# A change to a kernel

A Trainium2 kernel in Tile for eight cores. Each change is traced through the code before it is run; then its result is given, and at the end why.

## The inputs

From the reference program:

~~~python
D_MODEL = 1024
BATCH = 1
SEQ = 512
DEPTH = 2
CONV_WIDTH = D_MODEL
CONV_K = 3
HEAD_DIM = 64
V_HEAD_DIM = 2 * HEAD_DIM
N_DIFF_HEADS = D_MODEL // V_HEAD_DIM
QK_WIDTH = N_DIFF_HEADS * 2 * HEAD_DIM
ATTN_WIDTH = N_DIFF_HEADS * V_HEAD_DIM
ROT_DIM = HEAD_DIM // 4
ROPE_THETA = 500000.0
Q_BLOCK = 128
D_FF = ((8 * D_MODEL // 3 + 255) // 256) * 256
NORM_EPS = 1e-6
N_BRANCHES = 2
IN_WIDTH = 3 * CONV_WIDTH + 2 * QK_WIDTH + ATTN_WIDTH + N_BRANCHES * D_MODEL
kernel_name = "hybrid_gated_conv_diffattn_macaron_encoder"
_drawn_inputs = setup_float32
def setup_float32(seed: int = 0) -> dict:
    key = jax.random.key(0)
    ks = jax.random.split(key, 14)
    nrm = jax.random.normal
    D = D_MODEL
    return {
        "x": nrm(ks[0], (BATCH, SEQ, D), jnp.float32),
        "w_in": nrm(ks[1], (DEPTH, D, IN_WIDTH), jnp.float32) * D ** -0.5,
        "b_gate": nrm(ks[2], (DEPTH, N_BRANCHES * D), jnp.float32) * 0.01,
        "conv_w": nrm(ks[3], (DEPTH, CONV_K, CONV_WIDTH), jnp.float32) * CONV_K ** -0.5,
        "w_conv_out": nrm(ks[4], (DEPTH, CONV_WIDTH, D), jnp.float32) * CONV_WIDTH ** -0.5,
        "w_attn_out": nrm(ks[5], (DEPTH, ATTN_WIDTH, D), jnp.float32) * ATTN_WIDTH ** -0.5,
        "lam_vec": nrm(ks[6], (DEPTH, 4, HEAD_DIM), jnp.float32) * 0.1,
        "subln_w": 1.0 + 0.02 * nrm(ks[7], (DEPTH, V_HEAD_DIM), jnp.float32),
        "w_o": nrm(ks[8], (DEPTH, D, D), jnp.float32) * D ** -0.5,
        "ffn1_w13": nrm(ks[9], (DEPTH, D, 2 * D_FF), jnp.float32) * D ** -0.5,
        "ffn1_w2": nrm(ks[10], (DEPTH, D_FF, D), jnp.float32) * D_FF ** -0.5,
        "ffn2_w13": nrm(ks[11], (DEPTH, D, 2 * D_FF), jnp.float32) * D ** -0.5,
        "ffn2_w2": nrm(ks[12], (DEPTH, D_FF, D), jnp.float32) * D_FF ** -0.5,
        "norm_w": 1.0 + 0.02 * nrm(ks[13], (DEPTH, 6, D), jnp.float32),
    }
def setup_float32(seed=0):
    import zlib
    import numpy as np
    out = dict(_drawn_inputs(seed))
    spreads = {}
    factors = {'b_gate': 8.0, 'subln_w': 3.994}
    for name, (base, spread) in spreads.items():
        noise = np.random.default_rng([zlib.crc32(name.encode()), seed]).standard_normal(out[name].shape)
        drawn = base * np.exp(spread * noise) if base else spread * noise
        out[name] = __import__('jax').numpy.asarray(drawn.astype(out[name].dtype))
    for name, factor in factors.items():
        out[name] = (out[name] * factor).astype(out[name].dtype)
    return out
def setup_inputs():
    return {k: jnp.asarray(v).astype(jnp.bfloat16) for k, v in setup_float32(0).items()}
~~~

## The kernel

This version passes the check below. Parts that the changes do not touch are left out, as marked.

~~~python
import math
import ml_dtypes
import numpy as np
import concourse.bass as bass
from concourse import mybir
from concourse.masks import make_identity
BF = mybir.dt.bfloat16
F32 = mybir.dt.float32
I32 = mybir.dt.int32
ALU = mybir.AluOpType
ACTF = mybir.ActivationFunctionType
AX = mybir.AxisListType
SEQ, D, DEPTH, NK = 512, 1024, 2, 8
DFF, FS = 2816, 352
FBLK = [(0, 128), (128, 128), (256, 96)]
EPS = 1e-6
GROUPS = [list(range(8))]
CLAMP = 43.0
def input_shard_spec():
    ax = ("core_a", "core_b", "hbm")
    return {
        "x": (None, ax, None),
        "conv_w": (None, None, ax),
    }
# ... lines 25 to 43 left out
    def __init__(self, count=1):
        self.count, self.t = count, 0.0
class Stream:
    def __init__(self, gen, prio, at):
        self.gen, self.prio, self.base, self.fin, self.req, self.done = gen, prio, at, at, None, Event()
class Order:
    LAT = 0.13
    def __init__(self, locks):
        self.free = {"pe": 0.0, "act": 0.0, "dve": 0.0, "pool": 0.0, "dma": 0.0}
        self.locks, self.streams, self.cur, self.now = dict(locks), [], None, 0.0
        self.hold = 0
    def spawn(self, gen, prio):
        st = Stream(gen, prio, self.cur.fin if self.cur else 0.0)
        self.streams.append(st)
        return st
    def release(self, lock, n=1):
        self.locks[lock] += n
    def signal(self, ev):
        ev.count -= 1
        ev.t = max(ev.t, self.cur.fin)
    def advance(self, st):
        self.cur = st
        try:
            st.req = next(st.gen)
            if st.req[0] == "op":
                _, eng, cost, dep, prio = st.req
                if dep:
                    st.base = st.fin
        except StopIteration:
            self.signal(st.done)
            self.streams.remove(st)
    def run(self):
        while self.streams:
            best = None
            moved = False
            for st in sorted(self.streams, key=lambda q: q.prio):
                if st.req is None:
# ... lines 81 to 84 left out
                if k == "t":
                    st.fin = max(st.fin, st.base) + st.req[1]
                elif k == "wait":
                    if st.req[1].count > 0:
                        continue
                    st.fin = max(st.fin, st.req[1].t + st.req[2])
                elif k == "clear":
                    if self.hold:
                        continue
                    st.fin = max(st.fin, self.now)
                elif k == "acq":
                    if self.locks[st.req[1]] < st.req[2] + (st.req[3] if len(st.req) > 3 else 0):
                        continue
                    self.locks[st.req[1]] -= st.req[2]
                    st.fin = max(st.fin, self.now)
                else:
                    start = max(st.base, self.free[st.req[1]])
                    pr = st.prio if st.req[4] is None else st.req[4]
                    if best is None or (start, pr) < best[0]:
                        best = ((start, pr), st)
                    continue
                st.req = None
                moved = True
                break
            if moved:
                continue
            assert best is not None, "streams wait for each other"
            (start, _), st = best
            _, eng, cost, _, _ = st.req
# ... lines 114 to 118 left out
def op(eng, cost, dep=True, prio=None):
    return ("op", eng, cost, dep, prio)
def kernel(tc, ins, outs):
    nc = tc.nc
    V, S, T, G, SY = nc.vector, nc.scalar, nc.tensor, nc.gpsimd, nc.sync
# ... lines 124 to 127 left out
    with es:
        cp = es.enter_context(tc.sbuf_pool(name="const", bufs=1))
        wp = es.enter_context(tc.sbuf_pool(name="weights", bufs=1))
        sp = es.enter_context(tc.sbuf_pool(name="work", bufs=2))
        hp = es.enter_context(tc.sbuf_pool(name="xch", bufs=1))
        pp = es.enter_context(tc.psum_pool(name="psum", bufs=1))
        S.preload_act_table_set("natural_log_exp_and_others")
        xin = cp.tile([128, 2, 256], BF, name="xin")
        for h, q in enumerate((SY, S)):
            q.dma_start(out=xin[:, h], in_=ins["x"][0, 32 * h:32 * h + 32, :].rearrange("t (g c) -> g t c", g=4))
        nrm = cp.tile([96, 128], BF, name="nrm")
        S.dma_start(out=nrm[:], in_=ins["norm_w"][:, :, :].rearrange("l i (c p) -> (l i c) p", p=128))
        ident_t = cp.tile([128, 128], BF, name="ident")
        make_identity(nc, ident_t[:])
        ident = ident_t[:]
        ones_t = cp.tile([128, 128], BF, name="ones")
        V.memset(ones_t[:], 1.0 / 1024)
        ones = ones_t[:]
        blk = cp.tile([128, 128], F32, name="blk")
        rows = cp.tile([128, 32], F32, name="rows")
        V.tensor_reduce(rows[:], ident.rearrange("p (g t) -> p t g", t=32), axis=AX.X, op=ALU.add)
        V.tensor_scalar(blk[:].rearrange("p (g t) -> p g t", t=32), rows[:].unsqueeze(1).to_broadcast([128, 4, 32]), 1.0 / 1024, None, op0=ALU.mult)
        vecs = cp.tile([12, 128], BF, name="vecs")
        pid = SY.partition_id()
        quad = T.partition_id() & 3
        lamv = cp.tile([128, DEPTH * 4 * 64], BF, name="lamv")
        wtm = cp.tile([128, 256], BF, name="wtm")
        tab = cp.tile([128, 128 + 2 * SEQ], BF, name="tab")
        perm, tabc, tabs = tab[:, 0:128], tab[:, 128:128 + SEQ], tab[:, 128 + SEQ:128 + 2 * SEQ]
        od = Order({"mm": 8, "z0": 2, "z1": 2, "qt": 3})
        past, pace = [], []
        def mm(*args, **kw):
            past.append((od.now, T.matmul(*args, **kw)))
        def load(dst, src, after=None):
            d = SY.dma_start(out=dst, in_=src)
            if after is not None:
                tc.add_manual_dep(d.ins, after.ins.name, mybir.DependencyInfo(mybir.DependencyClass.Sync, mybir.DependencyReason.DATA), reason="pace weight loads")
                return
            while len(past) > 1 and past[1][0] <= od.now - 1.2:
                past.pop(0)
            if past:
                tc.add_manual_dep(d.ins, past[0][1].ins.name, mybir.DependencyInfo(mybir.DependencyClass.Sync, mybir.DependencyReason.DATA), reason="pace weight loads")
        class Ffn:
            def __init__(self, nm, l):
                self.nm, self.l = nm, l
                self.w13, self.w13s, self.got2, self.used = [], [], Event(), Event(2)
                self.got13, self.got13s = ([[Event(), Event()] for _ in range(4)] for _ in range(2))
                self.quarter = not (nm == "ffn2" and l == DEPTH - 1)
            def load(self):
                src = ins[self.nm + "_w13"]
                first = self.l == 0 and self.nm == "ffn1"
                base = (pid & 4) * 96 + 2048
                if self.quarter:
                    self.w13 = [wp.tile([128, 2, 2, 256], BF, name="w13_%d" % kk, tag="w13_%d" % kk, bufs=2) for kk in range(4)]
                self.w13s = [wp.tile([128, 2, 2, 384], BF, name="w13s%d" % kk, tag="w13s%d" % kk, bufs=1) for kk in range(4)]
                for n in range(8 if self.quarter else 0):
                    kk, gu = (n % 4, n // 4) if first else (n // 2, n % 2)
                    if first and n == 5:
                        yield "wait", started[0], 0.0
                    if not first:
                        yield "clear",
                    yield op("dma", 0.42, False)
                    load(self.w13[kk][:, :, gu, :], src[self.l, kk * 256:(kk + 1) * 256, bass.ds(pid * 256 + gu * DFF, 256)].rearrange("(k p) n -> p k n", p=128), pace[0] if first and n >= 5 else None)
                    od.signal(self.got13[kk][gu])
                if first:
                    yield "wait", started[1], 0.0
                w = 384 if self.quarter else FS
                for n in range(8):
                    kk, gu = n // 2, n % 2
                    yield "clear",
                    yield op("dma", 0.62, False)
                    load(self.w13s[kk][:, :, gu, 0:w], src[self.l, kk * 256:(kk + 1) * 256, bass.ds((base if self.quarter else pid * FS) + gu * DFF, w)].rearrange("(k p) n -> p k n", p=128))
                    od.signal(self.got13s[kk][gu])
                self.w2 = wp.tile([128, 5, D], BF, name="w2", tag="w2", bufs=1)
                src = ins[self.nm + "_w2"]
                for b in range(5 if self.quarter else 3):
                    if self.quarter:
                        m, o = 128, (pid * 256 + 128 * b if b < 2 else base + 128 * (b - 2))
                    else:
                        m, o = FBLK[b][1], pid * FS + FBLK[b][0]
                    yield "clear",
                    yield op("dma", 0.8, False)
                    load(self.w2[0:m, b, :], src[self.l, bass.ds(o, m), :])
                od.signal(self.got2)
        class Zw:
            def __init__(self, l):
                self.l, self.w, self.got, self.used = l, {}, [Event() for _ in range(7)], Event(2)
            def load(self):
                for s in (3, 4, 5, 2, 1, 0, 6):
                    n = 256 if s == 6 else 128
                    self.w[s] = wp.tile([128, 8, n], BF, name="wz%d" % s, tag="wz%d" % s, bufs=1)
                    for a in range(2):
                        yield "clear",
                        yield op("dma", 0.78, False)
                        load(self.w[s][:, 4 * a:4 * a + 4, :], ins["w_in"][self.l, 512 * a:512 * a + 512, bass.ds(pid * n + s * D, n)].rearrange("(k p) n -> p k n", p=128))
                    od.signal(self.got[s])
        class Wo:
            def __init__(self, l):
                self.l, self.w, self.got, self.used = l, [], [Event() for _ in range(3)], Event(2)
            def load(self):
                for i, nm in enumerate(("w_conv_out", "w_attn_out", "w_o")):
                    w = wp.tile([128, 8, D], BF, name=nm, tag=nm, bufs=1)
                    for q in range(8):
                        yield "clear",
                        yield op("dma", 0.82, False)
                        load(w[:, q, :], ins[nm][self.l, q * 128:q * 128 + 128, :])
                    self.w.append(w)
                    od.signal(self.got[i])
        def loader():
            prev = {}
            for l in range(DEPTH):
                for key in ("f1", "z", "o", "f2"):
                    if key == "f2":
                        yield "wait", sts[l]["sent0"], 0.0
                    if l:
                        yield "wait", W[key, l - 1].used, 0.0
                        yield "wait", settled[l - 1], 0.0
                    yield from W[key, l].load()
        hT = [[hp.tile([128, 8, 4, 32], BF, name="hT%d%d" % (h, a)) for a in range(2)] for h in range(2)]
        rs = [[hp.tile([128, 8, 4, 32], BF, name="rs%d%d" % (h, a)) for a in range(2)] for h in range(2)]
        pkc = hp.tile([128, 8, 2, 32], BF, name="pkc")
        pkg = [hp.tile([128, 8, 2, 32], BF, name="pkg%d" % h) for h in range(2)]
        at = [hp.tile([128, 8, 32], BF, name="at%d" % h) for h in range(2)]
        fin = [hp.tile([128, 8, 256], BF, name="fin%d" % h) for h in range(2)]
# ... lines 252 to 254 left out
        slots = iter(cc.sems)
        def xchg(dst, src, cost, **pat):
            od.hold += 1
            yield op("dma", cost, True, 0)
            od.hold -= 1
            s = next(slots)
            inc = cc.remote_dma_broadcast_einops(dst, src, remote_sem=s, **pat)
            cc.wait_inc(s, inc, acquire=[dst])
            yield "t", 0.8
        def ps(tag, shape, dt=F32):
            return pp.tile(shape, dt, name="ps_" + tag, tag=tag, bufs=8)
        lam_init = [0.8 - 0.6 * math.exp(-0.3 * l) for l in range(DEPTH)]
        def late_constants():
            yield "t", 9.0
            yield op("dma", 0.2)
            SY.dma_start(out=vecs[0:6, :], in_=ins["conv_w"][:, :, :].rearrange("l k p -> (l k) p"))
            SY.dma_start(out=vecs[6:8, :], in_=ins["subln_w"][:, :])
            for l in range(DEPTH):
                SY.dma_start(out=vecs[8 + 2 * l:10 + 2 * l, :], in_=ins["b_gate"][l, bass.ds(pid * 256, 256)].rearrange("(g p) -> g p", p=128))
            V.tensor_scalar(cvh[:], cv[:], 0.5, None, op0=ALU.mult)
            yield op("dma", 0.9)
            SY.dma_start(out=tab[:], in_=table[:, :])
            for g in range(4):
                yield op("dma", 0.2)
                SY.dma_start(out=wtm[32 * g:32 * g + 32], in_=ins["norm_w"][DEPTH - 1, 5, 256 * g:256 * g + 256].partition_broadcast(32))
            yield op("dma", 0.4)
            SY.dma_start(out=lamv[:], in_=ins["lam_vec"][:, :, :].rearrange("l a d -> (l a d)").partition_broadcast(128))
            yield "t", 4.0
            yield "acq", "mm", 1
            yield op("pe", 0.15)
            pv = ps("mm", [128, 12], BF)
            T.transpose(pv[:], vecs[:], ident[0:12, 0:12])
# ... lines 287 to 290 left out
            lam_prod = cp.tile([128, DEPTH * 2, 64], F32, name="lam_prod")
# ... lines 292 to 294 left out
            lam_s = cp.tile([128, DEPTH * 2], F32, name="lam_s")
            yield op("dve", 0.3)
            V.tensor_reduce(lam_s[:], lam_prod[:], axis=AX.X, op=ALU.add)
            lam_e = cp.tile([128, DEPTH * 2], F32, name="lam_e")
# ... lines 299 to 302 left out
            V.tensor_tensor(neglam[:], lev[:, :, 1], lev[:, :, 0], op=ALU.subtract)
            for l in range(DEPTH):
                V.tensor_scalar(neglam[:, l:l + 1], neglam[:, l:l + 1], -lam_init[l], None, op0=ALU.add)
                V.tensor_scalar(subw[:, l:l + 1], cx[:, 6 + l:7 + l], 1.0 - lam_init[l], None, op0=ALU.mult)
            for l in range(DEPTH):
                for j in range(3):
                    yield op("dve", 0.2)
                    V.tensor_scalar(taps[:, l, j, :], ident, cx[:, 3 * l + j:3 * l + j + 1], None, op0=ALU.mult)
        def nw(l, i, half):
            t = cvh if half else cv
            b = (l * 6 + i) * 8
            return t[:, b:b + 8].unsqueeze(2).to_broadcast([128, 8, 32])
        def rstd_of(sq, h, keep=None):
            v = sp.tile([128, 32], F32, name="rstd", tag="rstd%d" % h)
            yield "acq", "mm", 1
            yield op("pe", 0.21)
            p = ps("mm", [128, 32])
            for k in range(8):
# ... lines 321 to 323 left out
            S.activation(v[:], v[:], ACTF.Exp, bias=k_zero, scale=-0.5)
            if keep is not None:
                od.spawn(kept(keep, p), 3)
            else:
                od.release("mm")
            return v
        def kept(keep, p):
            yield op("dve", 0.08)
            V.tensor_scalar(keep[:], p[:], EPS, None, op0=ALU.add)
            od.release("mm")
        def bc(y):
            return y[:].unsqueeze(1).to_broadcast([128, 8, 32])
        def ht(tag, h, shape, dt):
            return sp.tile(shape, dt, name=tag, tag="%s%d" % (tag, h), bufs=1)
        class Mean:
            def __init__(self, h, n, weighted=True):
                self.h, self.n, self.i, self.p = h, n, 0, None
                self.ss = sp.tile([128, 2], F32, name="ss", tag="ss%d" % h)
                self.fw = ht("fw", h, [128, 256], F32) if weighted else None
            def add(self, f, width):
                i, self.i = self.i, self.i + 1
                junk = ht("sq", self.h, [128, 256], BF)
                yield op("act", 0.17 + 0.0008 * width)
                S.activation(junk[:, 0:width], f, ACTF.Square, accum_out=self.ss[:, i:i + 1])
            def sum(self, i):
                if i == 0:
                    yield "acq", "mm", 1
                    self.p = ps("mm", [128, 1])
                yield op("pe", 0.25)
                T.matmul(self.p[:], blk[:], self.ss[:, i:i + 1], start=(i == 0), stop=(i == self.n - 1))
            def rstd(self, bias):
                yield op("act", 0.4)
                v = sp.tile([128, 1], F32, name="rstd", tag="rstd%d" % self.h)
                S.activation(v[:], self.p[:], ACTF.Ln, bias=k_eps, scale=1.0)
                od.release("mm")
                S.activation(v[:], v[:], ACTF.Exp, bias=bias, scale=-0.5)
                return v
        def first_norm(h):
            m = Mean(h, 1, False)
            yield from m.add(xin[:, h], 256)
            od.hold += 1
# ... lines 365 to 369 left out
            yield "acq", "mm", 1
            yield op("pe", 0.22)
            pt = ps("mm", [128, 2, 128], BF)
            for c in range(2):
# ... lines 374 to 383 left out
            od.release("mm")
            pace.append(d)
            got_h[h] = sent
            od.hold -= 1
        def rows_of_x(h):
# ... lines 389 to 393 left out
            yield "acq", "mm", 1, 3
            yield op("pe", 0.3)
            p = ps("mm", [128, 2, 128])
            for c in range(2):
                for j, part in enumerate((hi, lo)):
                    for g in range(4):
                        T.matmul(p[32 * g:32 * g + 32, c], part[:, 2 * g + c, :], ident, start=(c == 0 and j == 0), stop=(c == 1 and j == 1), tile_position=(0, 32 * g))
            yield op("act", 0.26)
            x_tm[h] = ht("gz", h, [128, 256], F32)
            S.copy(x_tm[h][:], p[:].rearrange("p c f -> p (c f)"))
            od.release("mm")
        def send(h, hs, a):
            return od.spawn(xchg(hT[h][a][:].rearrange("p r k t -> p r (k t)"), hs[:].rearrange("p k t -> p (k t)"), 0.75, repeat="R p f -> S p R f"), od.cur.prio + 0.01 * a).done
        def bc4(r):
            return r[:].unsqueeze(1).to_broadcast([128, 4, 32])
        def pre_norm(h, l, i, src=None, keep=False):
            yield op("act", 0.31)
            sq = ht("sq", h, [128, 8, 32], BF)
            src = xT[h][:] if src is None else src
            S.activation(sq[:], src, ACTF.Square)
            yield op("dve", 0.34, False)
            xw = ht("fw", h, [128, 8, 32], F32)
            V.tensor_tensor(xw[:], src, nw(l, i, False), op=ALU.mult)
            od.hold += 1
            r = yield from rstd_of(sq, h, msq[h] if keep else None)
# ... lines 419 to 425 left out
            od.hold -= 1
        def squares(h, l, i, half, cross=False):
            sq, fw = ht("sq", h, [128, 8, 32], BF), ht("fw", h, [128, 8, 32], F32)
            s2 = ht("s2", h, [128, 8, 2, 32], BF) if cross else None
            def part(f, ks):
                n = (ks.stop - ks.start) / 8
                yield op("act", 0.08 + 0.2 * n)
                S.activation(sq[:, ks], f, ACTF.Square)
                yield op("dve", 0.07 + 0.27 * n, False)
                V.tensor_tensor(fw[:, ks], f, nw(l, i, half)[:, ks], op=ALU.mult)
                if cross:
                    od.spawn(crossed(ks, n), od.cur.prio)
            def crossed(ks, n):
                yield op("dve", 0.07 + 0.27 * n)
                V.scalar_tensor_tensor(s2[:, ks, 0], fw[:, ks], 2.0, xT[h][:, ks], op0=ALU.mult, op1=ALU.mult)
                yield op("act", 0.08 + 0.2 * n, False)
                S.activation(s2[:, ks, 1], fw[:, ks], ACTF.Square)
                od.signal(ready)
            ready = Event(8)
            return sq, fw, (s2, ready), part
        def post_norm(h, sq, fw):
            r = yield from rstd_of(sq, h)
            yield op("dve", 0.8)
            V.tensor_tensor(fw[:], fw[:], bc(r), op=ALU.mult)
            V.tensor_tensor(xT[h][:], fw[:], xT[h][:], op=ALU.add)
        def junction(h, sq, fw, cross, l, i):
            s2, ready = cross
            od.hold += 1
            ln, sd, r1, rho, c = (sp.tile([128, 32], F32, name=n, tag="%s%d" % (n, h), bufs=1) for n in ("ln", "sd", "r1", "rho", "cc"))
            yield "acq", "mm", 1
            yield op("pe", 0.21)
            p = ps("mm", [128, 32])
            for k in range(8):
# ... lines 459 to 465 left out
            def bulk():
                for a, ks in enumerate((lo, hi)):
                    yield op("dve", 0.2)
                    V.tensor_tensor(Y[:, ks], xT[h][:, ks], bc4(sd), op=ALU.mult)
                    yield op("dve", 0.2)
                    V.tensor_tensor(Y[:, ks], Y[:, ks], fw[:, ks], op=ALU.add)
                    yield op("dve", 0.2)
                    V.tensor_tensor(Yw[:, ks], Y[:, ks], nw(l, i, False)[:, ks], op=ALU.mult)
                    od.signal(made[a])
            def small():
                yield "wait", ready, 0.0
                yield "acq", "mm", 1
                yield op("pe", 0.27)
                p2 = ps("mm", [128, 2, 32])
                for k in range(8):
# ... lines 481 to 497 left out
            scaled = Event()
            od.signal(scaled)
            e = od.spawn(small(), od.cur.prio - 0.01).done
            od.spawn(bulk(), od.cur.prio)
# ... lines 502 to 515 left out
        def warm(need, us, spare=3):
            yield "acq", "mm", 1, spare
            p = ps("mm", [128, 128])
            while begun[0] < need:
                yield op("pe", us, False, 50)
                if begun[0] < need:
                    T.matmul(p[:], idle[:], idle[:], start=True, stop=True)
            od.release("mm")
        def mvh(h, k):
            return hT[h][k // 4][:, :, k % 4, :]
        def as_rt(ap):
            return ap.rearrange("p (r t) -> p r t", t=32)
        def ffn(h, l, i, nxt, pr):
            wt = W["f1" if i == 1 else "f2", l]
            last = nxt is None
            if last:
                od.spawn(rows_of_x(h), 6)
            acts = [None] * 3
            def gate_act(p, b, m, n):
                yield "acq", "z%d" % h, 1
                g = sp.tile([128, 256], F32, name="g", tag="gu%d" % h)
                z = sp.tile([128, 256], F32, name="sgz", tag="sgz%d" % h)
# ... lines 538 to 546 left out
                yield op("act", 0.19 + 0.00082 * n)
                S.activation(z, z, ACTF.Exp, bias=k_zero[0:m], scale=-1.0)
                yield op("dve", 0.07 + 0.00105 * n)
                V.tensor_tensor(z, z, g, op=ALU.mult)
            def swiglu(p, b, m, n, gated):
                yield "wait", gated, 0.0
                yield op("dve", 0.07 + 0.00105 * n)
                acts[b] = ht("act%d_" % b, h, [128, 256], BF)
                V.tensor_tensor(acts[b][0:m, 0:n], zs[b][0:m, 0:n], p[0:m, :], op=ALU.mult)
                od.release("z%d" % h)
                od.release("mm")
            zs = [None] * 3
            gated, done = [None] * 3, [None] * 3
            for n, (b, gu) in enumerate(((0, 0), (0, 1), (1, 0), (1, 1), (2, 0), (2, 1))):
                part4 = wt.quarter and b == 2
                o, m = FBLK[b] if not wt.quarter else (128 * b, 128)
                nt = 192 if part4 else 256
                got, w13 = (wt.got13, wt.w13) if wt.quarter and b < 2 else (wt.got13s, wt.w13s)
                yield "acq", "mm", 1, 2
                p = ps("mm", [128, nt])
                for k in range(0, 8, 2):
                    yield "wait", got[k // 2][gu], 2.0
                    yield "wait", got_h[h][k // 4], 0.0
                    yield op("pe", 0.21 if part4 else 0.265, k == 0 and gu == 0, pr)
                    if h == 0 and n == 0 and k == 0:
                        begun[0] += 1
                    for kk in (k, k + 1):
                        if part4:
                            for j in range(3):
                                mm(as_rt(p[:, 64 * j:64 * j + 64]), w13[k // 2][:, kk % 2, gu, 128 * j:128 * j + 128], hT[h][k // 4][:, bass.ds(quad * 2, 2), kk % 4, :], start=(kk == 0 and j == 0), stop=(kk == 7 and j == 2))
                        else:
                            mm(as_rt(p[0:m, :]), w13[k // 2][:, kk % 2, gu, o:o + m], mvh(h, kk), start=(kk == 0), stop=(kk == 7))
                if gu == 0:
                    gated[b] = od.spawn(gate_act(p, b, m, nt), 2 + 0.02 * b).done
                else:
                    done[b] = od.spawn(swiglu(p, b, m, nt, gated[b]), 1.9 + 0.02 * b).done
            yield "wait", wt.got2, 2.0
            sb = [ht("sb%d_" % a, h, [128, 8, 4, 32], BF) for a in range(2)]
            w2 = wt.w2
            def part(p, j, bs, first):
                if last:
                    yield from rows_part(p, j, bs, first)
                    return
                for jj in range(2):
                    c = (2 * j + jj) * 128
                    yield op("pe", 0.132 * len(bs) if bs[0] == 0 else 0.1, first and jj == 0, pr)
                    for b in bs:
                        if b < 2:
                            mm(p[:, jj, :], w2[:, b, c:c + 128], acts[b][:], start=(b == 0 and jj == 0), stop=False)
                        else:
                            for s in range(3):
                                mm(p[:, jj, bass.ds(quad * 64, 64)], w2[:, 2 + s, c:c + 128], acts[2][:, 64 * s:64 * s + 64], start=False, stop=(s == 2 and jj == 1))
            def rows_part(p, j, bs, first):
                p, c = p[:].rearrange("p a (b f) -> p (a b) f", b=2), 128 * (j // 2)
                for s in range(4):
                    if s % 2 == 0:
                        yield op("pe", 0.132 * len(bs), first and s == 0, pr)
                    tok = 32 * (4 * (j % 2) + s)
                    for b in bs:
                        m = FBLK[b][1]
                        for g in range(4):
                            mm(p[32 * g:32 * g + 32, s], acts[b][0:m, tok:tok + 32], w2[0:m, b, 256 * g + c:256 * g + c + 128], start=(b == 0 and s == 0), stop=(b == 2 and s == 3), tile_position=(0, 32 * g))
            def evac(p, j):
                dst = sb[j // 2][:, :, 2 * (j % 2):2 * (j % 2) + 2, :].rearrange("p s j t -> p j s t")
                src = p[:].rearrange("p j (s t) -> p j s t", t=32)
                if last:
                    dst = sb[j // 2][:].rearrange("p s k t -> p s (k t)")[:, 4 * (j % 2):4 * (j % 2) + 4]
                    src = p[:].rearrange("p a (b f) -> p (a b) f", b=2)
                yield op("dve", 0.6) if j % 2 else op("act", 0.48)
                (V.tensor_copy if j % 2 else S.copy)(dst, src)
                od.release("mm")
            early, outs_ = [], []
            yield "wait", done[0], 0.0
            yield "wait", done[1], 0.0
            for j in range(4):
                yield "acq", "mm", 1, 2
                early.append(ps("mm", [128, 2, 256]))
                yield from part(early[j], j, (0, 1), j == 0)
            if h == 1:
                od.spawn(warm(3 * l + (2 if i == 1 else 4), 0.08, 1), 50)
            yield "wait", done[2], 0.3
            od.hold += 1
            for j in range(4):
                p = early[j]
                yield from part(p, j, (2,), j == 0)
                outs_.append(od.spawn(evac(p, j), 1).done)
            od.signal(wt.used)
            if last:
                mean, summed = Mean(h, 2), Event()
            else:
                sq, fw, cross, norm_part = squares(h, l, i, True)
            def rows_norm(a, f):
                cols = slice(128 * a, 128 * a + 128)
                yield from mean.add(f, 128)
                yield op("dve", 0.2, False)
                V.tensor_tensor(mean.fw[:, cols], f, wtm[:, cols], op=ALU.mult)
                if a:
                    od.release("mm")
                    yield "wait", summed, 0.0
                yield from mean.sum(a)
                od.signal(summed)
            def reduce_part(a):
                for e in outs_[2 * a:2 * a + 2]:
# ... lines 650 to 653 left out
                if a:
                    yield "acq", "mm", 1
                    yield op("pe", 0.53)
                    f = ps("mm", [128, 4, 32])
                    for r in range(8):
# ... lines 659 to 672 left out
            for e in [od.spawn(reduce_part(a), 0.01 * a + 0.1 * h).done for a in range(2)]:
                yield "wait", e, 0.0
            if not last:
                yield from post_norm(h, sq, fw)
                yield from pre_norm(h, *nxt, keep=h == 0 and nxt[1] == 2)
                return
            r = yield from mean.rstd(k_lnhalf)
# ... lines 680 to 685 left out
            def store(q):
                rows = slice(64 * q, 64 * q + 64)
                yield from xchg(fin[h][rows], fo[rows], 0.75, repeat="R p f -> S p R f")
                yield op("dma", 1.5)
                for j in (2 * q, 2 * q + 1):
                    (S if h and j % 2 else SY).dma_start(out=dst[h, j], in_=fin[h][32 * j:32 * j + 32, :, :])
            for q in range(2):
                od.spawn(store(q), 0.1 * q)
        def proj(h, wz, s, p, pr, first, cols=slice(0, 128)):
            yield "wait", wz.got[s], 2.0
            for k in range(8):
                if k % 2 == 0:
                    yield "wait", got_h[h][k // 4], 0.0
                    yield op("pe", 0.265, first and k == 0, pr)
                    if h == 0 and first and k == 0:
                        begun[0] += 1
                mm(as_rt(p), wz.w[s][:, k, cols], mvh(h, k), start=(k == 0), stop=(k == 7))
        def mixer(h, l, st, pr):
            wz, wo = W["z", l], W["o", l]
            hs = slice(h * 256, h * 256 + 256)
            def rotate(i, p, dst, ev):
# ... lines 707 to 710 left out
                V.scalar_tensor_tensor(c[:], p[:, 0, :], sc, tabc[:, hs], op0=ALU.mult, op1=ALU.mult)
                yield op("dve", 0.34, False)
                V.scalar_tensor_tensor(s[:], p[:, 0, :], sc, tabs[:, hs], op0=ALU.mult, op1=ALU.mult)
                yield op("pe", 0.27)
                mm(p[:, 1, :], ident, c[:], start=True, stop=False)
                mm(p[:, 1, :], perm, s[:], start=False, stop=True)
                yield op("act", 0.26)
                S.copy(dst, p[:, 1, :])
                od.release("mm")
                od.signal(ev)
            def value(p):
                yield op("act", 0.26)
# ... lines 723 to 725 left out
                yield "acq", "mm", 1
                yield op("pe", 0.15)
                pt = ps("mm", [128, 2, 128], BF)
                for i in range(2):
# ... lines 730 to 732 left out
                od.release("mm")
                od.signal(st["vd"])
            def conv_h(p, hc):
                yield op("dve", 0.33)
                V.tensor_copy(hc[:], p[:])
                od.release("mm")
            def conv_in(p, hc, hd):
                yield "wait", hd, 0.0
                yield op("dve", 0.34)
                V.tensor_tensor(st["u"][:, 1:513].rearrange("p (r h t) -> p h r t", h=2, t=32)[:, h], as_rt(p[:]), as_rt(hc[:]), op=ALU.mult)
                od.release("mm")
                od.signal(st["rest"])
            def conv_gate(p):
                yield op("act", 0.26)
                S.copy(st["bg"][:].rearrange("p (r h t) -> p h r t", h=2, t=32)[:, h], as_rt(p[:]))
                od.release("mm")
                od.signal(st["rest"])
            def gates(p):
                z = ht("gz", h, [128, 2, 256], F32)
# ... lines 752 to 762 left out
                yield from xchg(pkg[h][:].rearrange("p r g t -> p r (g t)"), st["pkg"][h][:].rearrange("p r g t -> p r (g t)"), 0.4, rearrange="R p S f -> S p R f")
                od.signal(st["gated"][h])
            a_done, hd = None, None
            hc = ht("hc", h, [128, 256], BF)
            for n, sec in enumerate(("kqvhcbg", "kvhcbqg")[h]):
                yield "acq", "mm", 1, 2
                p = ps("mm", [128, 2, 256] if sec in "kqg" else [128, 256])
                if sec == "g":
                    for g in range(2):
                        yield from proj(h, wz, 6, p[:, g, :], pr, False, slice(g * 128, g * 128 + 128))
                else:
                    yield from proj(h, wz, {"b": 0, "c": 1, "h": 2, "q": 3, "k": 4, "v": 5}[sec], p[:, 0, :] if sec in "kq" else p[:], pr, n == 0)
                if sec == "k":
                    od.spawn(rotate(1, p, st["k"][:, hs], st["kd"]), 1.0)
                elif sec == "q":
                    od.spawn(rotate(0, p, st["q"][h][:], st["q"][2 + h]), 1.2)
                elif sec == "v":
                    od.spawn(value(p), 1.2)
                elif sec == "h":
                    hd = od.spawn(conv_h(p, hc), 1.25).done
                elif sec == "c":
                    od.spawn(conv_in(p, hc, hd), 1.25)
                elif sec == "b":
                    od.spawn(conv_gate(p), 1.25)
                else:
                    od.spawn(gates(p), 1.4 + h)
                if n == 2:
                    a_done = od.spawn(attn_half(h, st, l), 1 + 0.2 * h).done
                    if h == 0:
                        od.spawn(conv(st, l), 1.3)
            od.signal(wz.used)
            yield "wait", a_done, 0.0
            yield "wait", wo.got[1], 2.0
# ... lines 796 to 798 left out
            def mixed(a, p):
                jj = slice(4 * a, 4 * a + 4)
                r2 = lambda ap: ap.rearrange("p (r g) t -> p r g t", g=2)
                yield "wait", st["gated"][h], 0.0
                yield op("dve", 0.2, True, 0.5)
                V.tensor_tensor(r2(t[:, jj]), r2(p[:]), pkg[h][:, 4 + 2 * a:6 + 2 * a], op=ALU.mult)
                od.release("mm")
                yield "wait", st["conv"][h], 0.0
                yield op("dve", 0.2, True, 0.5)
                V.tensor_tensor(y[:, jj], t[:, jj], st["yc"][:, jj, h], op=ALU.add)
            for j in range(8):
                if j % 4 == 0:
                    yield "acq", "mm", 1
                    p = ps("mm", [128, 4, 32])
                if j % 2 == 0:
                    yield op("pe", 0.43, j == 0, 0.5 + 0.1 * h)
                for k in range(8):
                    mm(p[:, j % 4], wo.w[1][:, k, j * 128:(j + 1) * 128], at[h][:, k, :], start=(k == 0), stop=(k == 7))
# ... lines 817 to 820 left out
            p2 = ps("mm", [128, 8, 32])
            for k in range(8):
                if k % 4 == 0:
                    yield "wait", ys[k // 4], 0.0
                if k % 2 == 0:
                    yield op("pe", 0.43, k % 4 == 0, 0.5 + 0.1 * h)
                for j in range(8):
                    mm(p2[:, j], wo.w[2][:, k, j * 128:(j + 1) * 128], y[:, k, :], start=(k == 0 and j == 0), stop=(k == 7 and j == 7))
            od.signal(wo.used)
            if h == 0:
                od.spawn(warm(3 * l + 3, 0.08), 50)
            sq, fw, cross, norm_part = squares(h, l, 3, False, h == 0)
            yield from norm_part(p2[:], slice(0, 8))
            od.release("mm")
# ... lines 835 to 840 left out
            for a in range(2):
                yield "wait", got_h[h][a], 0.0
            od.signal(settled[l])
        def conv(st, l):
            wo = W["o", l]
            yield "wait", st["rest"], 0.0
            yield "acq", "mm", 1
            yield op("pe", 0.8)
            p = ps("mm", [128, 512])
            for j in range(3):
# ... lines 851 to 858 left out
            p = ps("mm", [128, 8, 2, 32])
            for j in range(8):
                if j % 2 == 0:
                    yield op("pe", 0.53, j == 0)
                for k in range(8):
                    mm(p[:, j], wo.w[0][:, k, j * 128:(j + 1) * 128], pkc[:, k], start=(k == 0), stop=(k == 7))
            both = Event(2)
            def gate_conv(h):
                yield "wait", st["gated"][h], 0.0
                yield op("dve", 0.34)
                V.tensor_tensor(st["yc"][:, :, h].rearrange("p (r g) t -> p r g t", g=2), p[:, :, h].rearrange("p (r g) t -> p r g t", g=2), pkg[h][:, 0:4], op=ALU.mult)
                od.signal(st["conv"][h])
                both.count -= 1
                if both.count == 0:
                    od.release("mm")
            for h in range(2):
                od.spawn(gate_conv(h), 0.6 + 0.6 * h)
        def attn_qt(h, qt, st, l, ah):
            yield "acq", "qt", 1
            nm = sp.tile([128, 2], F32, name="nm", bufs=3)
            pb = sp.tile([128, 2, 512], BF, name="pb", bufs=3)
            a = sp.tile([128, 512], BF, name="a", bufs=3)
            aT = sp.tile([128, 4, 128], BF, name="aT", bufs=3)
            r = sp.tile([128, 1], F32, name="r", bufs=3)
            ep = sp.tile([128, 1], F32, name="ep", bufs=3)
            junk = sp.tile([128, 128], BF, name="junk", bufs=3)
            def softmax(c):
                yield "acq", "mm", 1
                yield op("pe", 0.27)
                s = ps("mm", [128, 512])
                mm(s[:], st["q"][h][64 * c:64 * c + 64, qt * 128:qt * 128 + 128], st["k"][64 * c:64 * c + 64, :], start=True, stop=True)
                yield op("dve", 0.6)
                V.tensor_reduce(nm[:, c:c + 1], s[:], axis=AX.X, op=ALU.max, negate=True)
                yield op("act", 0.66)
                S.activation(pb[:, c, :], s[:], ACTF.Exp, bias=nm[:, c:c + 1], scale=1.0, accum_out=ah["s"][:, qt, c:c + 1])
                od.release("mm")
                if c:
# ... lines 896 to 906 left out
            if h == 0:
                od.signal(st["lead"])
            yield "acq", "mm", 1
            yield op("pe", 0.27)
            pt = ps("mm", [128, 4, 128], BF)
            for k in range(4):
# ... lines 913 to 917 left out
            yield "acq", "mm", 1
            yield op("pe", 0.27)
            o = ps("mm", [128, 128])
            for k in range(4):
# ... lines 922 to 928 left out
            on = sp.tile([128, 128], BF, name="on", bufs=3)
            V.tensor_scalar(on[:], o[:], y, None, op0=ALU.mult)
            od.release("mm")
            yield "acq", "mm", 1
            yield op("pe", 0.08)
            pt = ps("mm", [128, 128], BF)
            T.transpose(pt[:], on[:], ident)
# ... lines 936 to 939 left out
        def attn_half(h, st, l):
# ... lines 941 to 952 left out
            if h == 0:
                od.signal(st["sent0"])
            yield from xchg(at[h][:], as_rt(ah["snd"][:]), 0.3, rearrange="R p S f -> S p R f")
        W = {}
        for l in range(DEPTH):
            W["f1", l], W["f2", l], W["z", l], W["o", l] = Ffn("ffn1", l), Ffn("ffn2", l), Zw(l), Wo(l)
        xT = [cp.tile([128, 8, 32], F32, name="xT%d" % h) for h in range(2)]
        msq = [cp.tile([128, 32], F32, name="msq%d" % h) for h in range(2)]
# ... lines 961 to 963 left out
        neglam = cp.tile([128, DEPTH], F32, name="neglam")
        subw = cp.tile([128, DEPTH], F32, name="subw")
        cv = cp.tile([128, 96], F32, name="cv")
        cvh = cp.tile([128, 96], F32, name="cvh")
        cx = cp.tile([128, 12], F32, name="cx")
        gb = cp.tile([128, 4], F32, name="gb")
        idle = cp.tile([128, 128], BF, name="idle")
        V.memset(idle[:], 0.0)
        kb = cp.tile([128, 5], F32, name="kb")
        taps = cp.tile([128, DEPTH, 3, 128], BF, name="taps")
# ... lines 974 to 976 left out
        st = {
            "q": [sp.tile([128, 256], BF, name="q%d" % h, tag="q%d" % h, bufs=1) for h in range(2)],
            "k": sp.tile([128, 512], BF, name="kT", bufs=1),
            "v": sp.tile([128, 4, 128], BF, name="vv_", bufs=1),
            "u": sp.tile([128, 514], BF, name="u", bufs=1),
            "bg": sp.tile([128, 512], BF, name="bg", bufs=1),
            "pkc": sp.tile([128, 8, 2, 32], BF, name="pkc", bufs=1),
            "pkg": [sp.tile([128, 8, 2, 32], BF, name="pkg", tag="pkg%d" % h, bufs=1) for h in range(2)],
            "yc": sp.tile([128, 8, 2, 32], F32, name="yc", bufs=1),
# ... lines 986 to 990 left out
        def half(h):
            yield from first_norm(h)
            od.signal(started[h])
            for l in range(DEPTH):
                pr = 3 + l + 0.1 * h
                yield from ffn(h, l, 1, (l, 2), pr)
                yield from mixer(h, l, sts[l], pr + 0.2)
                yield from ffn(h, l, 5, (l + 1, 0) if l + 1 < DEPTH else None, pr + 0.4)
# ... lines 999 to 1006 left out
            pv = ps("mm", [128, 96], BF)
# ... lines 1008 to 1015 left out
            px = ps("mm", [128, 2, 2, 128], BF)
# ... lines 1017 to 1024 left out
        E = mybir.EngineType
# ... lines 1026 to 1030 left out
~~~

## The check

Each version is built for the chip and then run in the instruction-level simulator with its race detector on. The run must end, and the outputs must be finite and agree with the reference within bounds. A version can fail by a data race, a semaphore race, a deadlock, NaN or inf, wrong values, a read of memory that it has not written, or a refusal by the build. The simulator fills memory that was never written with NaN and refuses most reads of bytes that still belong to an earlier tile. Tile gives a tile its slot at its first write; tiles of one tag take their slots in the order in which the code first writes them, while other ready work may be reordered; a deadlock over slots is found when the kernel is built.

## Change 1, to the kernel above

~~~diff
--- before.py
+++ after.py
@@ -172,7 +172,7 @@
                 self.nm, self.l = nm, l
                 self.w13, self.w13s, self.got2, self.used = [], [], Event(), Event(2)
                 self.got13, self.got13s = ([[Event(), Event()] for _ in range(4)] for _ in range(2))
-                self.quarter = not (nm == "ffn2" and l == DEPTH - 1)
+                self.quarter = (nm, l) not in (("ffn1", 0), ("ffn2", DEPTH - 1))
             def load(self):
                 src = ins[self.nm + "_w13"]
                 first = self.l == 0 and self.nm == "ffn1"
@@ -181,23 +181,23 @@
                     self.w13 = [wp.tile([128, 2, 2, 256], BF, name="w13_%d" % kk, tag="w13_%d" % kk, bufs=2) for kk in range(4)]
                 self.w13s = [wp.tile([128, 2, 2, 384], BF, name="w13s%d" % kk, tag="w13s%d" % kk, bufs=1) for kk in range(4)]
                 for n in range(8 if self.quarter else 0):
+                    kk, gu = n // 2, n % 2
+                    yield "clear",
+                    yield op("dma", 0.42, False)
+                    load(self.w13[kk][:, :, gu, :], src[self.l, kk * 256:(kk + 1) * 256, bass.ds(pid * 256 + gu * DFF, 256)].rearrange("(k p) n -> p k n", p=128))
+                    od.signal(self.got13[kk][gu])
+                w = 384 if self.quarter else FS
+                for n in range(8):
                     kk, gu = (n % 4, n // 4) if first else (n // 2, n % 2)
                     if first and n == 5:
                         yield "wait", started[0], 0.0
                     if not first:
                         yield "clear",
-                    yield op("dma", 0.42, False)
-                    load(self.w13[kk][:, :, gu, :], src[self.l, kk * 256:(kk + 1) * 256, bass.ds(pid * 256 + gu * DFF, 256)].rearrange("(k p) n -> p k n", p=128), pace[0] if first and n >= 5 else None)
-                    od.signal(self.got13[kk][gu])
+                    yield op("dma", 0.62, False)
+                    load(self.w13s[kk][:, :, gu, 0:w], src[self.l, kk * 256:(kk + 1) * 256, bass.ds((base if self.quarter else pid * FS) + gu * DFF, w)].rearrange("(k p) n -> p k n", p=128), pace[0] if first and n >= 5 else None)
+                    od.signal(self.got13s[kk][gu])
                 if first:
                     yield "wait", started[1], 0.0
-                w = 384 if self.quarter else FS
-                for n in range(8):
-                    kk, gu = n // 2, n % 2
-                    yield "clear",
-                    yield op("dma", 0.62, False)
-                    load(self.w13s[kk][:, :, gu, 0:w], src[self.l, kk * 256:(kk + 1) * 256, bass.ds((base if self.quarter else pid * FS) + gu * DFF, w)].rearrange("(k p) n -> p k n", p=128))
-                    od.signal(self.got13s[kk][gu])
                 self.w2 = wp.tile([128, 5, D], BF, name="w2", tag="w2", bufs=1)
                 src = ins[self.nm + "_w2"]
                 for b in range(5 if self.quarter else 3):
~~~

### Trace

1. Hunks in order.
   - `self.quarter = (nm, l) not in (("ffn1", 0), ("ffn2", DEPTH - 1))`: layer 0's ffn1 now has `quarter` False. ffn2 of layer 1 stays False and the other two stay True.
   - The `w13` loop loses its `first` branch. It touches tag `w13_k` and events `got13`.
   - The `w13s` loop gains the `first` order, the `started[0]` wait and the `pace[0]` dependency. It touches tag `w13s%d` and `got13s`.
   - The `started[1]` wait now sits after the `w13s` loop and before the `w2` loads.

2. Is every `w13s` piece loaded for ffn1, layer 0? `kk, gu = (n % 4, n // 4)` gives n=0 (0,0), n=3 (3,0), n=4 (0,1), n=7 (3,1): all eight pairs. `w` is `FS` = 352. At pid 7, gu 1 the columns start at 2464 + 2816 = 5280 and end at 5632, which is 2 × 2816. In bounds, and columns 0:352 of each half are written.

3. Can the loader hang in `Order`? At n=5 it does `yield "wait", started[0], 0.0`. `half(0)` runs `first_norm`, then `od.signal(started[h])`, and `first_norm` does `pace.append(d)`, so `pace[0]` exists by then. In `ffn` the consumer selects `(wt.got13, wt.w13) if wt.quarter and b < 2 else (wt.got13s, wt.w13s)`, so the unsignalled `got13` and the empty `w13` list are not used here. Parts of `first_norm` are left out, but no printed wait forms a cycle.

4. Are the w13 products legal? `FBLK` gives o = 0, 128, 256 and m = 128, 128, 96. `part4` is False, so `nt` is 256. Block 2 reads `w13[k // 2][:, kk % 2, gu, 256:352]`, all loaded, and writes `p[0:96, :]`. `swiglu` writes `acts[b][0:m, 0:n]`, so `acts[2]` receives partitions 0:96 and columns 0:256. `gate_act` is partly left out; its printed line `bias=k_zero[0:m]` follows m. This stage holds up.

5. What does the `w2` load write? `for b in range(5 if self.quarter else 3)` makes three trips. With `FBLK`: b=0 writes `w2[0:128, 0, :]`, b=1 writes `w2[0:128, 1, :]`, b=2 writes `w2[0:96, 2, :]`. The last row is 7·352 + 256 + 96 = 2816, in bounds. Not written are `w2[96:128, 2, :]` and all of `w2[:, 3, :]` and `w2[:, 4, :]`. This is the first tile of tag `w2`, so no earlier load filled the slot either.

6. Which second product reads that? The call in `half` is `ffn(h, l, 1, (l, 2), pr)`, so `nxt` is not None and `last` is False. In `part` the branch is `if last: yield from rows_part(...)`, and it is `rows_part` that uses `FBLK[b][1]` and `w2[0:m, b, ...]`. The choice rests on `last`, not on `quarter`. Until now the only False `quarter` was ffn2 of layer 1, which is also the only `last`; the change separates the two.

7. Follow j=0, jj=0, c=0. For bs=(0, 1) the `b < 2` arm reads `w2[:, 0, 0:128]` and `w2[:, 1, 0:128]` against full `acts[0]` and `acts[1]`: written. For bs=(2,) the else arm loops s in 0..2:
   - s=0: stationary `w2[:, 2, 0:128]` on 128 partitions, of which 96:128 are unwritten; moving `acts[2][:, 0:64]`, with partitions 96:128 unwritten.
   - s=1: `w2[:, 3, 0:128]`, unwritten throughout.
   - s=2: `w2[:, 4, 0:128]`, unwritten throughout.

   A middle trip j=2, jj=0 has c=512 and the last j=3, jj=1 has c=896; both read the same missing blocks.

8. Could a line elsewhere fill these bytes? The only printed write to this `w2` is `load(self.w2[0:m, b, :], ...)`, and the only printed write to `acts` is in `swiglu`. Neither covers partitions 96:128 of block 2 in layer 0's ffn1. There is no memset of either. `wt.got2` signals after three trips, so waiting on it gives no more data.

9. Even with finite contents the sum would be off: the output columns are `bass.ds(quad * 64, 64)`, so block 2 reaches only 64 of 256 tokens, and from wrong `acts[2]` columns. That is a second, later fault.

10. Remaining place: tag `w13s` has one slot, and ffn2 of layer 0 takes it after ffn1's matmuls have read it, as the tags were shared before. Nothing printed turns on this. SBUF sizes do not grow, since the tile shapes are unchanged.

11. Weighing: the first fault met, on every core and every schedule, is the block-2 second product of layer 0's ffn1 reading `w2` blocks 3 and 4, and rows 96:128 of `w2` block 2 and `acts[2]`, which nothing has written. NaN in the PSUM sums would be its consequence, and the wrong token range is masked behind it. The forecast is a read of never-written memory.

Verdict before the run: it reads memory that it has not written, or goes out of bounds (chance of passing: 3 in 100).

### Result

The version read memory that it had not written, or went out of bounds.

~~~text
concourse.bass_interp.WorkerFailure: Worker process crashed during simulation: 2 (exit code 1), 3 (exit code 1), 5 (exit code 1), 7 (exit code 1), 8 (exit code 1)
Worker 2 raised RuntimeError: Attempt to read data for sbuf tensor w2_295 (id: 69) accessed memory that's partially uninitialized
(The other workers' errors are in this exception's `raised`, and on stderr.)
~~~

## Trying a fix

Steps 6 and 7 found it: worker 2's "partially uninitialized" read of `w2_295` is the second product of layer 0's ffn1. The repair must make `part` follow `wt.quarter`, contracting 96 rows of block 2 over all 256 tokens, which also cures step 9.

~~~diff
--- before.py
+++ after.py
@@ -592,6 +592,7 @@
                     yield op("pe", 0.132 * len(bs) if bs[0] == 0 else 0.1, first and jj == 0, pr)
                     for b in bs:
-                        if b < 2:
-                            mm(p[:, jj, :], w2[:, b, c:c + 128], acts[b][:], start=(b == 0 and jj == 0), stop=False)
+                        if b < 2 or not wt.quarter:
+                            m = FBLK[b][1]
+                            mm(p[:, jj, :], w2[0:m, b, c:c + 128], acts[b][0:m, :], start=(b == 0 and jj == 0), stop=(b == 2 and jj == 1))
                         else:
                             for s in range(3):
~~~

With `quarter` False, block 2 reads only `w2[0:96, 2, :]` and `acts[2][0:96, :]`, all written, and adds to every token; eight slices of 352 rows cover 2816 once. Blocks 0 and 1 keep m = 128, and the quarter arm is unchanged. The bank still has one start and one final stop. No tile grows. The remaining risks are left-out lines in `gate_act` and the changed load order, both minor because ffn2 of layer 1 already uses these shapes. Chance of passing: 88 in 100.

The patched version passed the check.

The pass confirms that the unwritten operands were the fault and that 96 rows over all 256 columns agree with the reference; the patched version was not run on a chip. The patch cures the fault and adds no order. It gives up no part of the change. The `0.1` in `op("pe", ...)` still describes the narrow block-2 product, but that cost only feeds the ordering model.

## Why change 1 failed

The rule comes from the check: a plain matmul's operand may be read only where its own tile has been written. The loader picks its layout by `quarter`, so the product that reads `w2` has to pick its form by `quarter` too. Before the change, the only ffn with `quarter` False was also the only `last` one, and `rows_part` reads `w2[0:m, b, ...]`, so choosing by `last` did no harm.

A chip would be harmed: its matmul would sum whatever those bytes hold, and the arm writes only 64 of the 256 token columns (not run).

The trace in hindsight. Steps 5 to 7 decided it and hold. Step 9's second fault is absent from the patched version for this ffn, whose block-2 product writes `p[:, jj, :]`. Step 3 touched the partly omitted `first_norm` and step 4 the partly omitted `gate_act`; the pass of the patched version settles both doubts. Whether `acts[2]` rows 96:128 would also have been refused was not run separately.

To carry over. When a flag that selects a layout is changed for one more instance, check every consumer of that layout, above all one that picks its form by a different flag that used to coincide with it.
